# A change to a kernel

A Trainium2 kernel in Tile. Each change is traced through the code before it is run; then its result is given, and at the end why.

## The inputs

From the reference program:

~~~python
D_MODEL = 1024
BATCH = 1
SEQ = 1024
DEPTH = 2
GRID_W = 64
CTX_LEN = 256
N_EVEN = (DEPTH + 1) // 2
N_ODD = DEPTH // 2
EPS = 1e-6
CHUNK = 64
HA = 8
DKA = 64
DVA = 64
WA = HA * DVA
HB = 8
PB = 64
D_INNER = HB * PB
N_GROUPS = 2
D_STATE = 128
CONV_W = 5
XBC_DIM = D_INNER + 2 * N_GROUPS * D_STATE
REC_SPLITS = (HA * DKA, HA * DKA, HA * DKA, WA, WA, D_INNER, D_INNER, N_GROUPS * D_STATE, N_GROUPS * D_STATE, HB, HB)
IN_COLS = 3 * HA * DKA + 2 * WA + 2 * D_INNER + 2 * N_GROUPS * D_STATE + 2 * HB
H_C = 8
NOPE = 128
ROPE = 64
VH = 128
Q_LORA = 384
KV_LORA = 256
ROPE_THETA = 10000.0
Q_BLOCK = 128
ATTN_SCALE = 1.0 / math.sqrt(NOPE + ROPE)
N_EXPERTS = 16
EXPERT_FF = 1024
CAP_FACTOR = 2
kernel_name = 'hybrid_hgrn2_ssd_mla_ecmoe_diffusion'
~~~

The reference program's inputs, by name, type and shape:

~~~text
x: float32 [1, 1024, 1024]
c: float32 [1, 1024]
ctx: float32 [1, 256, 1024]
c_ctx: float32 [1024]
w_mod: float32 [2, 1024, 6144]
b_mod: float32 [2, 6144]
norm_mix: float32 [2, 1024]
norm_ffn: float32 [2, 1024]
norm_out: float32 [1024]
w_in: float32 [1, 1024, 4112]
w_out_rec: float32 [1, 1024, 1024]
conv_w: float32 [1, 5, 1024]
conv_b: float32 [1, 1024]
lb_gamma: float32 [2, 2, 512]
dt_bias: float32 [1, 2, 8]
a_log: float32 [1, 2, 8]
d_skip: float32 [1, 8]
hgrn_norm: float32 [1, 512]
mamba_norm: float32 [1, 512]
w_dq: float32 [1, 1024, 384]
q_norm: float32 [1, 384]
w_uq: float32 [1, 384, 1536]
w_dkv: float32 [1, 1024, 256]
kv_norm: float32 [1, 256]
w_ukv: float32 [1, 256, 2048]
w_kr: float32 [1, 1024, 64]
w_o: float32 [1, 1024, 1024]
w_router: float32 [2, 1024, 16]
w_gate: float32 [2, 16, 1024, 1024]
w_up: float32 [2, 16, 1024, 1024]
w_down: float32 [2, 16, 1024, 1024]
~~~

## The kernel

This version passes the check below. Parts that the changes do not touch are left out, as marked.

~~~python
import math
from contextlib import ExitStack
import numpy as np
import concourse.bass as bass
import concourse.tile as tile
from concourse import mybir
from concourse.masks import make_identity
F32 = mybir.dt.float32
F32R = mybir.dt.float32r
I32 = mybir.dt.int32
U32 = mybir.dt.uint32
U8 = mybir.dt.uint8
AF = mybir.ActivationFunctionType
OP = mybir.AluOpType
AX = mybir.AxisListType
PSUM = bass.MemoryType.PSUM
D = 1024
KT = 8
TC = 256
TL = 1024
T = TC + TL
NT = T // 128
EPS = 1e-6
NE = 16
GROUPS = ((0, 256), (256, 512), (768, 512))
class Kernel:
    def __init__(self, tc, io, out, scratch):
        self.tc, self.nc, self.io, self.out = tc, tc.nc, io, out
# ... lines 29 to 31 left out
    def mm3(self, out, a, b, first, last, skip=False):
        mm = self.nc.tensor.matmul
        mm(out, a[0], b[0], start=first, stop=False, skip_group_check=skip)
        mm(out, a[0], b[1], start=False, stop=False, skip_group_check=skip)
        mm(out, a[1], b[0], start=False, stop=last, skip_group_check=skip)
    def split(self, hi, lo, src):
        self.nc.scalar.activation(hi, src, AF.Copy)
        self.nc.vector.tensor_sub(lo, src, hi)
# ... lines 40 to 46 left out
    def constants(self):
        nc, io = self.nc, self.io
        c = self.c = self.ctx.enter_context(self.tc.tile_pool(name="consts", bufs=1))
        self.ident = c.tile([128, 128], F32, name="ident")
# ... lines 51 to 57 stand in the diff
        self.mods = self.scratch("mods", [2, 2, 6 * D])
        jp = c.tile([128, 128], F32, name="jp")
        nc.gpsimd.iota(jp, pattern=[[1, 128]], base=0, channel_multiplier=-1,
# ... lines 61 to 66 left out
    def layer0_constants(self, pool, psum):
        nc, io = self.nc, self.io
# ... lines 69 to 72 left out
        p = psum.tile([128, 512], F32, name="tp", tag="tp")
# ... lines 74 to 84 left out
        self.lb = pool.tile([128, 3, 8], F32, name="lb")
# ... lines 86 to 88 left out
    def ssd_constants(self, pool):
        nc, io = self.nc, self.io
        def mask(name, op):
            m = pool.tile([128, 128], F32, name=name)
            nc.vector.tensor_scalar(m, self.jp, 0.0, None, op0=op)
            return m
        self.le = mask("m_le", OP.is_ge)
        self.ge = mask("m_ge", OP.is_le)
        self.gt = mask("m_gt", OP.is_lt)
        self.lt = mask("m_lt", OP.is_gt)
        self.offd = mask("m_offd", OP.not_equal)
        self.ones = pool.tile([128, 128], F32, name="ones")
        nc.vector.memset(self.ones, 1.0)
        self.dtb = self.row_bcast(pool, "dtb", io["dt_bias"], 16)
        self.alog = self.row_bcast(pool, "alog", io["a_log"], 16)
        self.dsk = self.row_bcast(pool, "dsk", io["d_skip"], 8)
        self.mbn = self.row_bcast(pool, "mbn", io["mamba_norm"], 512)
    def gla_constants(self, pool):
        nc, io = self.nc, self.io
        self.amask = []
        for name, op in (("am_f", OP.is_ge), ("am_b", OP.is_le)):
            m = pool.tile([128, 128], F32, name=name)
            nc.vector.tensor_scalar(m, self.jp, 0.0, None, op0=op)
            nc.vector.memset(m[0:64, 64:128], 0.0)
            nc.vector.memset(m[64:128, 0:64], 0.0)
            for r in (32, 96):
                nc.vector.memset(m[r:r + 32, r - 32:r], 1.0 if op == OP.is_ge else 0.0)
            self.amask.append(m.rearrange("p (c t) -> p c t", c=2)[:, None, :, :].to_broadcast([128, 2, 2, 64]))
        self.zero = pool.tile([128, 32], F32, name="zero")
        nc.vector.memset(self.zero, 0.0)
        self.reset = pool.tile([128, T], F32, name="reset")
        nc.vector.memset(self.reset, 1.0)
        nc.vector.memset(self.reset[:, 0:T:64], 0.0)
        self.hgn = self.row_bcast(pool, "hgn", io["hgrn_norm"], 512)
    def mod_inputs(self, pool, psum):
        nc, io = self.nc, self.io
        cc = pool.tile([48, 128], F32, name="cc")
        nc.sync.dma_start(cc[0:8, :], io["c"].rearrange("b (k p) -> (b k) p", p=128))
        nc.sync.dma_start(cc[8:16, :], io["c_ctx"].rearrange("(k p) -> k p", p=128))
        nc.sync.dma_start(cc[16:32, :], io["norm_mix"].rearrange("l (k p) -> (l k) p", p=128))
        nc.sync.dma_start(cc[32:48, :], io["norm_ffn"].rearrange("l (k p) -> (l k) p", p=128))
        p = psum.tile([128, 512], F32, name="tp", tag="tp")
        nc.tensor.transpose(p[:, :48], cc, self.ident[:48, :48])
        nc.vector.memset(self.sT, 0.0)
# ... lines 133 to 169 stand in the diff
            xs = []
            n = len(tiles)
            ss = pool.tile([128, n], F32, name="ss", bufs=2)
# ... lines 173 to 181 left out
            for k in range(KT):
                p = psum.tile([128, 512], F32, name="tp", tag=ptag, bufs=2)
# ... lines 184 to 188 left out
                nc.vector.tensor_scalar(a[:, :w], p[:, :w], self.G[l][:, i, k:k + 1],
                                        self.modT[l][:, 8 * i + k:8 * i + k + 1], op0=OP.mult, op1=OP.add)
                self.split(ahi[:, k, o], alo[:, k, o], a[:, :w])
    def load_x0(self, x, t):
# ... lines 193 to 232 stand in the diff
        nc.scalar.activation(u, u, AF.Exp, scale=-1.0)
        nc.vector.tensor_scalar(w1, u, 1.0, None, op0=OP.add)
# ... lines 235 to 244 left out
        self.la = pool.tile(n16, F32, name="la")
# ... lines 246 to 253 left out
        ps = psum.tile([128, 2, 512], F32, name="sA", tag="sA")[:, 0]
# ... lines 255 to 257 left out
        self.ex = pool.tile([128, 3, 2, NT, 8], F32, name="ex")
        nc.scalar.activation(self.ex.rearrange("p a d t h -> p (a d t h)"), ps[:, :480], AF.Exp)
        for d in range(2):
            nc.vector.tensor_mul(self.ex[:, 1, d], self.ex[:, 1, d], dt[:, :, 8 * d:8 * d + 8])
# ... lines 262 to 272 stand in the diff
            ps = psum.tile([128, 512], F32, name="mm", tag="mm")
            for k in range(KT):
                self.mm3(ps[:, :n], (hi[:, k, :], lo[:, k, :]),
                         (self.ahi[:, k, o:o + n], self.alo[:, k, o:o + n]), k == 0, k == KT - 1)
            evac(o, n, ps[:, :n])
    def slot(self, name, n=T):
        t = self.slots.tile([128, T + 8], F32, name=name, tag="slot", bufs=self.nslots)
        return t[:, :n]
    def conv_col(self, wp, psum, ct):
        nc = self.nc
        u = self.slot(f"cu{ct}", T + 8)
        for lo_, hi_ in ((0, 2), (258, 262), (1286, 1288)):
            nc.vector.memset(u[:, lo_:hi_], 0.0)
        def evac(o, n, p):
            s = 2 + o if o == 0 else 6 + o
            nc.scalar.activation(u[:, s:s + n], p, AF.Copy)
        self.project_t(wp, psum, 3072 + 128 * ct, evac)
        y = self.slot(f"cy{ct}", T + 8)
        w = lambda j: self.colp[:, 8 * j + ct:8 * j + ct + 1]
        n = T + 4
        nc.vector.tensor_scalar(y[:, :n], u[:, 0:n], w(0), None, op0=OP.mult)
        for j in range(1, 5):
            nc.vector.scalar_tensor_tensor(y[:, :n], u[:, j:j + n], w(j), y[:, :n], op0=OP.mult, op1=OP.add)
        c = self.slot(f"cc{ct}")
        b = self.colp[:, 40 + ct:41 + ct]
# ... lines 298 to 392 stand in the diff
                nc.vector.tensor_mul(yf[:, :256], yf[:, :256], z[:, :256])
                nc.vector.tensor_mul(yf[:, 256:], y, z[:, 256:])
                ss = work.tile([128, 1], F32, name="yss", bufs=2)
                nc.scalar.activation(z, yf, AF.Square, accum_out=ss)
# ... lines 397 to 477 stand in the diff
                hi_ = slice(lo_.start + 32, lo_.start + 64)
                both = slice(lo_.start, hi_.stop)
# ... lines 480 to 484 left out
                for h in range(2):
                    ch = slice(64 * h, 64 * h + 64)
                    for col, n, d, to in parts:
                        nc.tensor.matmul(p[32 * j:32 * j + 32, h, col:col + n],
                                         self.zero[ch, :] if d is None else res[d][0][ch, so],
                                         res[d or 0][1][ch, to], start=True, stop=True, skip_group_check=True)
            am = [work.tile([128, 2, 2, 64], F32, name=f"am{d}", bufs=2) for d in range(2)]
# ... lines 492 to 500 stand in the diff
                ops = []
                for half in range(2):
                    n = 2 * blk + half
# ... lines 504 to 519 stand in the diff
        nc.vector.tensor_mul(g, g, self.hgn[:, None, 128 * c:128 * c + 128].to_broadcast([128, NT, 128]))
        nc.vector.tensor_mul(oh, oh, r.rearrange("p (t h) -> p t h", h=2)[:, :, :, None].to_broadcast([128, NT, 2, 64]))
# ... lines 522 to 524 left out
    def row_const(self, pool, name, src, bufs=1, parts=128):
# ... lines 526 to 528 left out
    def out_weights(self, pool, w):
        hi = pool.tile([128, KT, D], F32R, name="owh")
        lo = pool.tile([128, KT, D], F32R, name="owl")
        for k in range(KT):
            raw = pool.tile([128, D], F32, name="owr", bufs=2)
# ... lines 534 to 554 left out
        ss = pool.tile([128, 1], F32, name="rss", bufs=2)
        nc.scalar.activation(h, xm, AF.Square, accum_out=ss)
# ... lines 557 to 564 left out
        for half in range(2):
            p = psum.tile([128, 512], F32, name="tp", tag="tp", bufs=2)
# ... lines 567 to 620 left out
        raw = ring.tile(shape, F32, name="wc", tag="wc", bufs=self.nraw)
        nc.sync.dma_start(raw, src)
        hi = pool.tile(shape, F32R, name="wch", tag="wch", bufs=self.nsplit)
        lo = pool.tile(shape, F32R, name="wcl", tag="wcl", bufs=self.nsplit)
# ... lines 625 to 627 left out
        nc, io = self.nc, self.io
        two = len(routes) == 2
        rows = [xs[0], xs[1].rearrange("t (j f) -> (t j) f", j=4) if two else None]
        wg, wu, wd = io["w_gate"][l], io["w_up"][l], io["w_down"][l]
        tp = lambda: psum.tile([128, 512], F32, name="tp", tag="tp", bufs=2)
# ... lines 633 to 743 left out
    def tail(self, l, w_out, fetch, streams):
        tc, nc, io = self.tc, self.nc, self.io
        with tc.tile_pool(name=f"m{l}c", bufs=1, reuse_waits="tile") as mc, \
                tc.tile_pool(name=f"m{l}r", bufs=1, reuse_waits="tile") as ring:
            aff = [mc.tile([NE, n], F32, name=f"aff{n}") for n in (TL, TC)[:len(streams)]]
            with tc.tile_pool(name=f"m{l}m", bufs=1, reuse_waits="tile") as pool, \
                    tc.tile_pool(name=f"m{l}p", bufs=1, space=PSUM, reuse_waits="tile") as psum:
# ... lines 751 to 773 left out
            with tc.tile_pool(name=f"m{l}x", bufs=1, reuse_waits="tile") as pool, \
                    tc.tile_pool(name=f"m{l}q", bufs=1, space=PSUM, reuse_waits="tile") as psum:
# ... lines 776 to 789 left out
        for half in range(2):
            p = psum.tile([128, 512], F32, name="tp", tag="tp", bufs=2)
# ... lines 792 to 820 left out
    def split_weight(self, pool, name, src, shape, bufs=1, view=None):
        raw = pool.tile(shape, F32, name=name + "r", bufs=bufs)
        dst = raw if view is None else view(raw)
        for k in range(shape[1]):
            self.nc.sync.dma_start(dst[:, k], src[:, k])
        hi = pool.tile(shape, F32R, name=name + "h", bufs=bufs)
        lo = pool.tile(shape, F32R, name=name + "l", bufs=bufs)
# ... lines 828 to 830 left out
        nc, io = self.nc, self.io
# ... lines 832 to 868 left out
        ss = pool.tile([128, 2], F32, name="lss", bufs=2)
# ... lines 870 to 884 left out
        p = psum.tile([128, 512], F32, name="tp", tag="tp", bufs=2)
# ... lines 886 to 896 left out
        p = psum.tile([128, 512], F32, name="tp", tag="tp", bufs=2)
# ... lines 898 to 900 left out
        p = psum.tile([128, 512], F32, name="qr", tag="qr", bufs=1)
        for k in range(3):
            self.mm3(p, (cqt[0][:, k, lo_], cqt[1][:, k, lo_]), (wqr[0][:, k, :], wqr[1][:, k, :]), k == 0, k == 2)
        qr = pool.tile([128, 8, 64], F32, name="qr", bufs=2)
# ... lines 905 to 907 left out
        nc, io = self.nc, self.io
        cqt, ckt, krs = lat
        scale = 1.0 / math.sqrt(192.0)
        wkv = io["w_ukv"][0].rearrange("(k p) (h c) -> p k h c", p=128, c=256)
        wuq = io["w_uq"][0].rearrange("(k p) (h c) -> p k h c", p=128, c=192)
        tp = lambda: psum.tile([128, 512], F32, name="tp", tag="tp", bufs=2)
# ... lines 914 to 986 left out
                    o = pool.tile([128, 256], F32, name="oh", bufs=2)
                    nc.scalar.activation(o, p[:, :256], AF.Copy)
                    nc.gpsimd.dma_start(self.od[h, :, 256 * qp:256 * qp + 256], o)
    def layer1(self):
        tc = self.tc
        with tc.tile_pool(name="l1c", bufs=1, reuse_waits="tile") as pc:
            cqt = [pc.tile([128, 3, TL], F32R, name=f"cqt{j}") for j in range(2)]
            ckt = [pc.tile([128, 2, T], F32R, name=f"ckt{j}") for j in range(2)]
            krs = pc.tile([128, T], F32R, name="krs")
# ... lines 996 to 1002 stand in the diff
                self.attention(lat, pool, psum)
    def final_norm(self):
        nc = self.nc
        with self.tc.tile_pool(name="fin", bufs=1, reuse_waits="tile") as pool:
            g = self.row_const(pool, "no", self.io["norm_out"])
            for t in range(8):
# ... lines 1009 to 1012 left out
                ss = pool.tile([128, 1], F32, name="fss", bufs=4)
# ... lines 1014 to 1037 left out
    def _layer0(self, stop):
        tc, nc = self.tc, self.nc
        self.igz = self.scratch("igz", [4, 128, NT, 384])
        self.y0 = self.scratch("y0", [T, 256])
        self.ocat = self.scratch("ocat", [T, D])
        with tc.tile_pool(name="l0a", bufs=1) as pa, \
                tc.tile_pool(name="l0ps", bufs=1, space=PSUM) as psum:
            class PS:
                def tile(_, shape, dt, name=None, tag=None, bufs=2):
                    return psum.tile(shape, dt, name=name, tag=tag, bufs=2)
            ps = PS()
# ... lines 1049 to 1077 stand in the diff
    ang = np.stack([pos // 64, pos % 64], 1).astype(np.float32)[:, :, None] * inv
    return np.concatenate([np.cos(ang).reshape(TL, 32), np.sin(ang).reshape(TL, 32)], 1).astype(np.float32)
# ... lines 1080 to 1082 left out
def kernel(**inputs):
# ... lines 1084 to 1086 left out
    arrays, io = {}, {}
    for name in _INS:
        a = np.ascontiguousarray(inputs[name])
        arrays[f"in_{name}"] = a
        io[name] = nc.dram_tensor(f"in_{name}", a.shape, mybir.dt.from_np(a.dtype), kind="ExternalInput").ap()
    arrays["rope"] = rope_table()
    io["rope"] = nc.dram_tensor("rope", (TL, 64), F32, kind="ExternalInput").ap()
    out = nc.dram_tensor("out", (1, TL, D), F32, kind="ExternalOutput").ap()
    with tile.TileContext(nc) as tc:
        Kernel(tc, io, out, lambda name, shape, dt=F32: tc.dram_tile(shape, dt, name=name)).build()
    r = _run(nc, [arrays], core_ids=[0])
    return r.results[0]["out"]
~~~

## The check

Each version is built for the chip and then run in the instruction-level simulator with its race detector on. The run must end, and the outputs must be finite and agree with the reference within bounds. A version can fail by a data race, a semaphore race, a deadlock, NaN or inf, wrong values, a read of memory that it has not written, or a refusal by the build. The simulator fills memory that was never written with NaN and refuses most reads of bytes that still belong to an earlier tile. Tile gives a tile its slot at its first write; tiles of one tag take their slots in the order in which the code first writes them, while other ready work may be reordered; a deadlock over slots is found when the kernel is built. The race detector takes semaphore waits and drains, with what follows from them, as order. Queue order serves between TensorE's matmuls and transposes, except in the row-tile case below; on another engine it does not order a compute instruction's write after an earlier compute instruction's read, whatever the distance. It also counts as data races, when nothing orders them, two engines on one PSUM bank and 32-partition quadrant, reads included; two matmuls from different row tiles of one tiling mode into one bank and quadrant; and two Pool instructions in which different Q7 cores both read or both write the same 16 partitions, the cores being counted from each operand's start partition. A wait on an engine's compute instruction covers its earlier compute instructions. Most reads of SBUF or PSUM bytes last written under another tensor's name are refused, padding included.

## Change 1, to the kernel above

~~~diff
--- before.py
+++ after.py
@@ -51,7 +51,7 @@
         make_identity(nc, self.ident)
         self.mhalf = c.tile([128, 32], F32, name="mhalf")
         nc.vector.memset(self.mhalf, -0.5)
-        self.modT = [c.tile([128, 96], F32, name=f"modT{l}") for l in range(2)]
+        self.modT = [c.tile([128, 32], F32, name=f"modT{l}") for l in range(2)]
         self.G = [c.tile([128, 2, 8], F32, name=f"G{l}") for l in range(2)]
         self.gnT = c.tile([128, 32], F32, name="gnT")
         self.sT = c.tile([128, KT, 32], F32, name="sT")
@@ -133,37 +133,35 @@
         for i in range(2):
             nc.scalar.activation(self.sT[:, :, i], p[:, 8 * i:8 * i + 8], AF.Silu)
         nc.vector.tensor_copy(self.gnT, p[:, 16:48])
-    def mod_round(self, l, r, pool, psum, ptag):
+    def mod_round(self, l, r, pool, psum, ptag, wtile=None, column=False):
         nc, io = self.nc, self.io
         ps = psum.tile([128, 2, 512], F32, name="mod", tag=ptag)[:, 0]
-        bm = pool.tile([128, 512], F32, name="bm", bufs=2)
+        bm = pool.tile([128, 512], F32, name="bm", bufs=1)
         b = io["b_mod"]
         nc.gpsimd.dma_start(bm, bass.AP(tensor=b.tensor, offset=b.offset + l * 6 * D + 2048 * r,
                                         ap=[[512, 4], [0, 32], [1, 512]]))
         for k in range(KT):
-            w = pool.tile([128, 2048], F32, name="wm", bufs=3)
+            w = wtile() if wtile else pool.tile([128, 2048], F32, name="wm", bufs=3)
             nc.sync.dma_start(w, io["w_mod"][l, 128 * k:128 * k + 128, 2048 * r:2048 * r + 2048])
             for j in range(4):
                 nc.tensor.matmul(ps[32 * j:32 * j + 32, :], self.sT[:, k, :], w[:, 512 * j:512 * j + 512],
                                  start=(k == 0), stop=(k == KT - 1), skip_group_check=True)
-        mv = pool.tile([128, 512], F32, name="mv", bufs=2)
+        mv = pool.tile([128, 512], F32, name="mv", bufs=1)
         nc.vector.tensor_add(mv, ps, bm)
         for i in range(2):
             dst = self.mods[l, i, 2048 * r:2048 * r + 2048].rearrange("(j f) -> j f", f=512)
-            (nc.sync if r == 0 else nc.gpsimd).dma_start(dst, mv[i::32, :])
-    def mod_columns(self, l, pool, psum, first, ptag="tp"):
-        nc = self.nc
-        n = 2 if first else 6
-        mr = pool.tile([96, 128], F32, name="mr", bufs=1)
-        for v in range(n):
-            src = self.mods[l, :, D * v:D * v + D].rearrange("i (k p) -> i k p", p=128)
-            nc.sync.dma_start(mr[16 * v:16 * v + 16, :], src)
-        p = psum.tile([128, 512], F32, name="tp", tag=ptag)
-        nc.tensor.transpose(p[:, :16 * n], mr[:16 * n, :], self.ident[:16 * n, :16 * n])
-        nc.vector.tensor_copy(self.modT[l][:, :16 * n], p[:, :16 * n])
-        for i in range(2):
-            nc.vector.scalar_tensor_tensor(self.G[l][:, i, :], self.modT[l][:, 16 + 8 * i:24 + 8 * i], 1.0,
-                                           self.gnT[:, 8 * l:8 * l + 8], op0=OP.add, op1=OP.mult)
+            nc.gpsimd.dma_start(dst, mv[i::32, :])
+        if column:
+            p = psum.tile([128, 512], F32, name="tp", tag="tp", bufs=2)
+            for c in range(4):
+                nc.tensor.transpose(p[:, 128 * c:128 * c + 128], mv[:, 128 * c:128 * c + 128], self.ident)
+            src = p.rearrange("p (c j r) -> p j c r", c=4, r=32)
+            dst = self.modT[l].rearrange("p (v i j c) -> p v i j c", v=2, i=2, c=4)
+            for i in range(2):
+                for v in range(2):
+                    nc.vector.tensor_copy(dst[:, v, i], src[:, 2 * v:2 * v + 2, :, i])
+                nc.vector.scalar_tensor_tensor(self.G[l][:, i, :], self.modT[l][:, 16 + 8 * i:24 + 8 * i], 1.0,
+                                               self.gnT[:, 8 * l:8 * l + 8], op0=OP.add, op1=OP.mult)
     def a_transposed(self, l, groups, load, pool, psum, ahi, alo, ptag="tp", base=0):
         nc = self.nc
         for i, tiles in groups:
@@ -193,40 +191,42 @@
         src = self.io["ctx"][0, 128 * t:128 * t + 128, :] if t < 2 else \
             self.io["x"][0, 128 * (t - 2):128 * (t - 2) + 128, :]
         self.nc.sync.dma_start(x, src)
-    def token_major(self, pool, psum):
-        nc, io = self.nc, self.io
-        w_in = io["w_in"][0].rearrange("(k p) n -> p k n", p=128)
-        for c in range(4):
-            hi = pool.tile([128, KT, 388], F32R, name="whi", bufs=2)
-            lo = pool.tile([128, KT, 388], F32R, name="wlo", bufs=2)
-            for q in range(4):
-                raw = pool.tile([128, 2, 388], F32, name="wraw", bufs=3)
-                ks = slice(2 * q, 2 * q + 2)
-                for j, base in enumerate((1536, 2048, 2560)):
-                    nc.sync.dma_start(raw[:, :, 128 * j:128 * j + 128],
-                                      w_in[:, ks, base + 128 * c:base + 128 * c + 128])
-                nc.sync.dma_start(raw[:, :, 384:388], w_in[:, ks, 4096 + 4 * c:4100 + 4 * c])
-                self.split(hi[:, ks, :], lo[:, ks, :], raw)
-            for t in range(NT):
-                ps = psum.tile([128, 512], F32, name="mm", tag="mm")
-                o = slice(128 * t, 128 * t + 128)
-                for k in range(KT):
-                    self.mm3(ps[:, :388], (self.ahi[:, k, o], self.alo[:, k, o]), (hi[:, k, :], lo[:, k, :]),
-                             k == 0, k == KT - 1)
-                tm = pool.tile([128, 384], F32, name="tm", bufs=3)
-                sg = pool.tile([128, 128], F32, name="sgz", bufs=3)
-                nc.scalar.activation(tm[:, 0:128], ps[:, 0:128], AF.Copy)
-                nc.scalar.activation(tm[:, 128:256], ps[:, 128:256], AF.Sigmoid)
-                nc.scalar.activation(sg, ps[:, 256:384], AF.Sigmoid)
-                nc.vector.tensor_mul(tm[:, 256:384], ps[:, 256:384], sg)
-                nc.vector.tensor_copy(self.dt[:, t, 4 * c:4 * c + 4], ps[:, 384:388])
-                nc.gpsimd.dma_start(self.igz[c, :, t, :].rearrange("p (j f) -> p j f", j=3),
-                                    tm.rearrange("p (j f) -> p j f", j=3))
+    def wslot(self, wp, n, dt=F32R):
+        return wp.tile([128, n], dt, name="w", tag="w", bufs=4)
+    def token_major(self, kind, half, wp, psum):
+        nc = self.nc
+        w_in = self.io["w_in"][0].rearrange("(k p) n -> p k n", p=128)
+        j = "igz".index(kind)
+        col = 1536 + 512 * j + 256 * half
+        n = 264 if kind == "z" else 256
+        hi = self.wslot(wp, KT * 264).rearrange("p (k n) -> p k n", n=264)[:, :, :n]
+        lo = self.wslot(wp, KT * 264).rearrange("p (k n) -> p k n", n=264)[:, :, :n]
+        for q in range(4):
+            raw = wp.tile([128, 2, 264], F32, name="wraw", bufs=2)
+            ks = slice(2 * q, 2 * q + 2)
+            nc.sync.dma_start(raw[:, :, :256], w_in[:, ks, col:col + 256])
+            if kind == "z":
+                nc.sync.dma_start(raw[:, :, 256:264], w_in[:, ks, 4096 + 8 * half:4104 + 8 * half])
+            self.split(hi[:, ks, :], lo[:, ks, :], raw[:, :, :n])
+        for t in range(NT):
+            ps = psum.tile([128, 512], F32, name="mm", tag="mm")
+            o = slice(128 * t, 128 * t + 128)
+            for k in range(KT):
+                self.mm3(ps[:, :n], (self.ahi[:, k, o], self.alo[:, k, o]), (hi[:, k, :], lo[:, k, :]),
+                         k == 0, k == KT - 1)
+            tm = wp.tile([128, 256], F32, name="tm", bufs=2)
+            nc.scalar.activation(tm, ps[:, :256], AF.Copy if kind == "i" else AF.Sigmoid)
+            if kind == "z":
+                nc.vector.tensor_mul(tm, ps[:, :256], tm)
+                nc.vector.tensor_copy(self.dt[:, t, 8 * half:8 * half + 8], ps[:, 256:264])
+            nc.gpsimd.dma_start(self.igz[2 * half:2 * half + 2, :, t, 128 * j:128 * j + 128]
+                                .rearrange("c p n -> p c n"), tm.rearrange("p (c n) -> p c n", c=2))
     def step_sizes(self, pool, work, psum):
         nc = self.nc
         n16 = [128, NT, 16]
         dt = self.dt
-        w = lambda name: work.tile(n16, F32, name=name)
+        tmp = self.slot("sp").rearrange("p (j t h) -> p j t h", t=NT, h=16)
+        w = lambda name: tmp[:, ("sp_u", "sp_w", "sp_d", "sp_l", "sp_r").index(name)]
         nc.vector.tensor_add(dt, dt, self.dtb[:, None, :].to_broadcast(n16))
         u, w1, d, l, r = w("sp_u"), w("sp_w"), w("sp_d"), w("sp_l"), w("sp_r")
         nc.scalar.activation(u, dt, AF.Abs)
@@ -262,11 +262,11 @@
     def project_t(self, wp, psum, col, evac):
         nc = self.nc
         w_in = self.io["w_in"][0].rearrange("(k p) n -> p k n", p=128)
-        hi = wp.tile([128, KT, 128], F32R, name="chi", bufs=2)
-        lo = wp.tile([128, KT, 128], F32R, name="clo", bufs=2)
-        for q in range(4):
-            raw = wp.tile([128, 2, 128], F32, name="craw", bufs=4)
-            ks = slice(2 * q, 2 * q + 2)
+        w = self.wslot(wp, 2 * KT * 128).rearrange("p (j k n) -> p j k n", j=2, n=128)
+        hi, lo = w[:, 0], w[:, 1]
+        for q in range(2):
+            raw = wp.tile([128, 4, 128], F32, name="craw", tag="wraw", bufs=2)
+            ks = slice(4 * q, 4 * q + 4)
             nc.sync.dma_start(raw, w_in[:, ks, col:col + 128])
             self.split(hi[:, ks, :], lo[:, ks, :], raw)
         for o, n in GROUPS:
@@ -298,95 +298,110 @@
         nc.scalar.activation(c[:, 0:TC], y[:, 0:TC], AF.Silu, bias=b)
         nc.scalar.activation(c[:, TC:], y[:, TC + 4:T + 4], AF.Silu, bias=b)
         return c
-    def ssd_group(self, g, wp, work, psum):
-        nc = self.nc
+    def ssd_columns(self, g, wp, psum):
+        ct = self.conv_col(wp, psum, 6 + g)
         bt = self.conv_col(wp, psum, 4 + g)
-        ct = self.conv_col(wp, psum, 6 + g)
-        xt = [self.conv_col(wp, psum, 2 * g + j) for j in range(2)]
+        return ct, bt, [self.conv_col(wp, psum, 2 * g + j) for j in range(2)]
+    def ssd_turn(self, cols, psum):
+        nc = self.nc
+        ct, bt, xt = cols
         btok = self.slot("btok").rearrange("p (t n) -> p t n", n=128)
         xtok = [self.slot(f"xtok{j}").rearrange("p (t n) -> p t n", n=256) for j in range(2)]
-        for t0 in range(0, NT, 4):
-            n = min(4, NT - t0)
-            p = psum.tile([128, 512], F32, name="tp", tag="tp")
-            for j in range(n):
-                nc.tensor.transpose(p[:, 128 * j:128 * j + 128], bt[:, 128 * (t0 + j):128 * (t0 + j) + 128], self.ident)
-            nc.scalar.activation(btok[:, t0:t0 + n, :], p[:, :128 * n].rearrange("p (t n) -> p t n", n=128), AF.Copy)
-        x_of = lambda b: xtok[b // 5][:, b % 5, :]
         for b in range(NT):
             p = psum.tile([128, 512], F32, name="tp", tag="tp")
-            for j in range(2):
-                nc.tensor.transpose(p[:, 128 * j:128 * j + 128], xt[j][:, 128 * b:128 * b + 128], self.ident)
-            nc.scalar.activation(x_of(b), p[:, :256], AF.Copy)
+            o = slice(128 * b, 128 * b + 128)
+            for j, src in enumerate((*xt, bt)):
+                nc.tensor.transpose(p[:, 128 * j:128 * j + 128], src[:, o], self.ident)
+            nc.scalar.activation(xtok[b // 5][:, b % 5, :], p[:, :256], AF.Copy)
+            nc.scalar.activation(btok[:, b, :], p[:, 256:384], AF.Copy)
+        return ct, bt, btok, xtok
+    def ssd_scan(self, g, cols, work, psum):
+        nc = self.nc
+        ct, bt, btok, xtok = cols
+        x_of = lambda b: xtok[b // 5][:, b % 5, :]
         hs = slice(4 * g, 4 * g + 4)
         h64 = lambda ap: ap.rearrange("p (h v) -> p h v", v=64)
+        head = lambda ap: ap[:, :, None].to_broadcast([128, 4, 64])
+        two = lambda: psum.tile([128, 2, 512], F32, name="sA", tag="sA")
+        def gained(d, b, p):
+            xw = work.tile([128, 256], F32, name="xw", bufs=2)
+            nc.vector.tensor_mul(h64(xw), h64(x_of(b)), head(self.ex[:, 1, d, b, hs]))
+            nc.tensor.matmul(p, btok[:, b, :], xw, start=True, stop=True)
         def update(d, b, s_in, s_out, p):
-            xw = work.tile([128, 256], F32, name="xw", bufs=3)
-            nc.vector.tensor_mul(h64(xw), h64(x_of(b)), self.ex[:, 1, d, b, hs][:, :, None].to_broadcast([128, 4, 64]))
-            nc.tensor.matmul(p[:, :256], btok[:, b, :], xw, start=True, stop=True)
             if s_in is None:
-                nc.vector.tensor_copy(s_out, p[:, :256])
+                nc.vector.tensor_copy(s_out, p)
                 return
-            tmp = work.tile([128, 256], F32, name="stmp", bufs=2)
-            nc.vector.tensor_mul(h64(tmp), h64(s_in), self.ex[:, 2, d, b, hs][:, :, None].to_broadcast([128, 4, 64]))
-            nc.vector.tensor_add(s_out, tmp, p[:, :256])
+            nc.vector.tensor_mul(h64(s_out), h64(s_in), head(self.ex[:, 2, d, b, hs]))
+            nc.vector.tensor_add(s_out, s_out, p)
         sb = [self.slot(f"sb{j}").rearrange("p (t n) -> p t n", n=256) for j in range(2)]
         sb_of = lambda b: sb[b // 5][:, b % 5, :]
         order = [1, 0] + list(range(9, 1, -1))
-        for j in range(NT - 1):
-            b, nb = order[j], order[j + 1]
-            update(1, b, sb_of(b) if j else None, sb_of(nb),
-                   psum.tile([128, 2, 512], F32, name="sA", tag="sA")[:, 0])
-        s = None
-        for b in range(NT):
+        for j0 in range(0, NT - 1, 3):
+            part = [(j, order[j]) for j in range(j0, j0 + 3)]
+            p = two()
+            ps = (p[:, 0, 0:256], p[:, 0, 256:512], p[:, 1, 0:256])
+            for (j, b), q in zip(part, ps):
+                gained(1, b, q)
+            for (j, b), q in zip(part, ps):
+                update(1, b, sb_of(b) if j else None, sb_of(order[j + 1]), q)
+        def kernel_of(b):
             o = slice(128 * b, 128 * b + 128)
-            p1 = psum.tile([128, 2, 512], F32, name="sA", tag="sA")
-            pd, py, p = p1[:, 0], p1[:, 1, 0:256], p1[:, 1, 256:512]
-            nc.tensor.matmul(p[:, :128], bt[:, o], ct[:, o], start=True, stop=True)
+            p = two()
+            pd, pc = p[:, 0], p[:, 1, 0:128]
+            nc.tensor.matmul(pc, bt[:, o], ct[:, o], start=True, stop=True)
             cb = work.tile([128, 128], F32, name="cb", bufs=2)
-            nc.vector.tensor_mul(cb, p[:, :128], self.offd)
+            nc.vector.tensor_mul(cb, pc, self.offd)
             dg = work.tile([128, 1], F32, name="dg", bufs=2)
             jk = work.tile([128, 128], F32, name="jk", bufs=1)
-            nc.vector.scalar_tensor_tensor(jk, p[:, :128], 1.0, self.ident, op0=OP.mult, op1=OP.mult, accum_out=dg)
+            nc.vector.scalar_tensor_tensor(jk, pc, 1.0, self.ident, op0=OP.mult, op1=OP.mult, accum_out=dg)
             co = work.tile([128, 4], F32, name="co", bufs=2)
             nc.vector.scalar_tensor_tensor(co, self.dt2[:, b, hs], dg, self.dsk[:, hs], op0=OP.mult, op1=OP.add)
             for h in range(4):
                 for d, (lm, wm) in enumerate(((self.gt, self.le), (self.lt, self.ge))):
                     q = 8 * d + 4 * g + h
-                    L = work.tile([128, 128], F32, name="L", bufs=4)
-                    nc.vector.tensor_scalar(L, lm, self.la[:, b, q:q + 1], None, op0=OP.mult)
+                    L = work.tile([128, 128], F32, name="L", bufs=6)
+                    nc.scalar.activation(L, lm, AF.Copy, scale=self.la[:, b, q:q + 1])
                     nc.vector.scalar_tensor_tensor(L, self.ident, self.lndt[:, b, q:q + 1], L, op0=OP.mult, op1=OP.add)
                     nc.tensor.matmul(pd[:, 128 * h:128 * h + 128], L, wm, start=(d == 0), stop=(d == 1))
             m = work.tile([128, 4, 128], F32, name="m", bufs=2)
             nc.scalar.activation(m, pd.rearrange("p (h t) -> p h t", t=128), AF.Exp)
             nc.vector.tensor_mul(m, m, cb[:, None, :].to_broadcast([128, 4, 128]))
+            return m, co
+        s = None
+        nxt = kernel_of(0)
+        for b in range(NT):
+            o = slice(128 * b, 128 * b + 128)
+            m, co = nxt
+            if b + 1 < NT:
+                nxt = kernel_of(b + 1)
+            p = two()
+            py, pu = p[:, 1, 0:256], p[:, 1, 256:512]
+            st = (s, sb_of(b) if b != 1 else None)
+            for d in range(2):
+                if st[d] is not None:
+                    nc.tensor.matmul(p[:, 0, 256 * d:256 * d + 256], ct[:, o], st[d], start=True, stop=True)
+            if b < NT - 1:
+                gained(0, b, pu)
             for h in range(4):
                 nc.tensor.matmul(py[:, 64 * h:64 * h + 64], m[:, h, :], x_of(b)[:, 64 * h:64 * h + 64],
                                  start=True, stop=True)
-            y = work.tile([128, 256], F32, name="y", bufs=2)
-            nc.vector.tensor_mul(h64(y), h64(x_of(b)), co[:, :, None].to_broadcast([128, 4, 64]))
-            nc.vector.tensor_add(y, y, py)
-            p2 = psum.tile([128, 2, 512], F32, name="sA", tag="sA")
-            st = (s, sb_of(b) if b != 1 else None)
-            if any(a is not None for a in st):
-                pi = p2[:, 0]
-                for d in range(2):
-                    if st[d] is not None:
-                        nc.tensor.matmul(pi[:, 256 * d:256 * d + 256], ct[:, o], st[d], start=True, stop=True)
-                for d in range(2):
-                    if st[d] is not None:
-                        w = work.tile([128, 256], F32, name="yw", bufs=2)
-                        nc.vector.tensor_mul(h64(w), h64(pi[:, 256 * d:256 * d + 256]),
-                                             self.ex[:, 0, d, b, hs][:, :, None].to_broadcast([128, 4, 64]))
-                        nc.vector.tensor_add(y, y, w)
             if b < NT - 1:
                 s2 = work.tile([128, 256], F32, name="sf", bufs=2)
-                update(0, b, s, s2, p2[:, 1])
+                update(0, b, s, s2, pu)
                 s = s2
+            y = work.tile([128, 256], F32, name="y", bufs=2)
+            nc.vector.tensor_mul(h64(y), h64(x_of(b)), head(co))
+            nc.vector.tensor_add(y, y, py)
+            for d in range(2):
+                if st[d] is not None:
+                    w = work.tile([128, 256], F32, name="yw", bufs=2)
+                    nc.vector.tensor_mul(h64(w), h64(p[:, 0, 256 * d:256 * d + 256]), head(self.ex[:, 0, d, b, hs]))
+                    nc.vector.tensor_add(y, y, w)
             if g == 0:
                 nc.gpsimd.dma_start(self.y0[o, :], y)
             else:
-                yf = work.tile([128, 512], F32, name="yf", bufs=2)
-                z = work.tile([128, 512], F32, name="z", bufs=2)
+                yf = work.tile([128, 512], F32, name="yf", bufs=1)
+                z = work.tile([128, 512], F32, name="z", bufs=1)
                 nc.sync.dma_start(yf[:, :256], self.y0[o, :])
                 nc.sync.dma_start(z.rearrange("p (c n) -> p c n", n=128),
                                   self.igz[:, :, b, 256:384].rearrange("c p n -> p c n"))
@@ -397,81 +412,92 @@
                 r = self.rstd(work, ss, 1, 512)
                 nc.vector.scalar_tensor_tensor(yf, yf, r, self.mbn, op0=OP.mult, op1=OP.mult)
                 nc.gpsimd.dma_start(self.ocat[o, 512:1024], yf)
-    def gla_pair(self, c, wp, work, psum):
-        nc = self.nc
-        v = self.slot("v").rearrange("p (t n) -> p t n", n=128)
-        nc.sync.dma_start(v, self.igz[c, :, :, 0:128])
+    def gla_columns(self, c, wp, psum):
+        nc = self.nc
         q = self.slot("q")
         def evac_q(o, n, p):
-            s = work.tile([128, 512], F32, name="qs", bufs=2)
-            nc.scalar.activation(s[:, :n], p, AF.Sigmoid)
-            nc.vector.tensor_mul(q[:, o:o + n], p, s[:, :n])
+            nc.scalar.activation(q[:, o:o + n], p, AF.Sigmoid)
+            nc.vector.tensor_mul(q[:, o:o + n], p, q[:, o:o + n])
         self.project_t(wp, psum, 128 * c, evac_q)
-        res = []
-        c64 = lambda ap: ap.rearrange("p (n t) -> p n t", t=64)
+        ks = []
         for d in range(2):
             k = self.slot(f"k{d}")
             self.project_t(wp, psum, 512 * (d + 1) + 128 * c,
                            lambda o, n, p, k=k: nc.scalar.activation(k[:, o:o + n], p, AF.Sigmoid))
+            ks.append(k)
+        return q, ks
+    def gla_gates(self, c, q, ks, work):
+        nc = self.nc
+        c64 = lambda ap: ap.rearrange("p (n t) -> p n t", t=64)
+        res = []
+        for d, k in enumerate(ks):
             lb = lambda j: self.lb[:, j, 4 * d + c:4 * d + c + 1]
-            la = self.slot(f"la{d}")
-            nc.scalar.activation(la, k, AF.Ln, scale=lb(1), bias=lb(0))
+            b = self.slot(f"b{d}")
+            nc.scalar.activation(b, k, AF.Ln, scale=lb(1), bias=lb(0))
             nc.vector.tensor_scalar(k, k, lb(2), lb(1), op0=OP.mult, op1=OP.add)
-            b = la
             if d == 0:
-                nc.vector.tensor_tensor_scan(b, self.reset, la, 0.0, op0=OP.mult, op1=OP.add)
+                nc.vector.tensor_tensor_scan(b, self.reset, b, 0.0, op0=OP.mult, op1=OP.add)
                 ref, last = 32, 63
             else:
-                nc.vector.tensor_tensor_scan(b[:, ::-1], self.reset, la[:, ::-1], 0.0, op0=OP.mult, op1=OP.add)
+                nc.vector.tensor_tensor_scan(b[:, ::-1], self.reset, b[:, ::-1], 0.0, op0=OP.mult, op1=OP.add)
                 ref, last = 31, 0
+            ga = work.tile([128, 3, 20], F32, name=f"ga{d}", bufs=2)
             br = work.tile([128, 20], F32, name="br", bufs=2)
             nc.vector.tensor_copy(br, b[:, ref:T:64])
-            ga = work.tile([128, 3, 20], F32, name="ga", bufs=2)
             nc.vector.tensor_sub(ga[:, 0], b[:, last:T:64], br)
             nc.vector.tensor_copy(ga[:, 1], b[:, last:T:64])
             nc.vector.tensor_copy(ga[:, 2], br)
             nc.scalar.activation(ga, ga, AF.Exp)
             nc.vector.tensor_sub(c64(b), c64(b), br[:, :, None].to_broadcast([128, 20, 64]))
-            e = self.slot(f"e{d}")
-            nc.scalar.activation(e, b, AF.Exp, scale=-1.0)
-            nc.vector.tensor_mul(k, k, e)
+            for o, n in GROUPS:
+                e = work.tile([128, 512], F32, name="e", bufs=2)
+                nc.scalar.activation(e[:, :n], b[:, o:o + n], AF.Exp, scale=-1.0)
+                nc.vector.tensor_mul(k[:, o:o + n], k[:, o:o + n], e[:, :n])
             nc.scalar.activation(b, b, AF.Exp)
             nc.vector.tensor_mul(b, b, q)
-            qi = self.slot(f"qi{d}")
-            nc.vector.tensor_mul(c64(qi), c64(b), ga[:, 2, :, None].to_broadcast([128, 20, 64]))
-            kt = self.slot(f"kt{d}").rearrange("p (t n) -> p t n", n=128)
-            for t0 in range(0, NT, 4):
-                n = min(4, NT - t0)
-                p = psum.tile([128, 512], F32, name="tp", tag="tp")
-                for j in range(n):
-                    nc.tensor.transpose(p[:, 128 * j:128 * j + 128], k[:, 128 * (t0 + j):128 * (t0 + j) + 128],
-                                        self.ident)
-                nc.scalar.activation(kt[:, t0:t0 + n, :], p[:, :128 * n].rearrange("p (t n) -> p t n", n=128), AF.Copy)
-            ts = c64(self.slot(f"ts{d}"))
-            order = list(range(20)) if d == 0 else [3, 2, 1, 0] + list(range(19, 3, -1))
-            for j0 in range(0, 19, 10):
-                part = order[j0:min(j0 + 10, 19)]
-                p = psum.tile([128, 2, 512], F32, name="sA", tag="sA")
-                for j, n in enumerate(part):
-                    ro = slice(64 * (n % 2), 64 * (n % 2) + 64)
-                    for h in range(2):
-                        ch = slice(64 * h, 64 * h + 64)
-                        nc.tensor.matmul(p[ch, n % 2, 64 * (j // 2):64 * (j // 2) + 64], kt[ro, n // 2, ch], v[ro, n // 2, ch],
-                                         start=True, stop=True)
-                for j, n in enumerate(part):
-                    u = p[:, n % 2, 64 * (j // 2):64 * (j // 2) + 64]
-                    nxt = ts[:, order[j0 + j + 1], :]
-                    if j0 + j == 0:
-                        nc.vector.tensor_scalar(nxt, u, ga[:, 0, n:n + 1], None, op0=OP.mult)
-                    else:
-                        w = work.tile([128, 64], F32, name="vacc", bufs=3)
-                        nc.vector.tensor_scalar(w, u, ga[:, 0, n:n + 1], None, op0=OP.mult)
-                        nc.vector.scalar_tensor_tensor(nxt, ts[:, n, :], ga[:, 1, n:n + 1], w,
-                                                       op0=OP.mult, op1=OP.add)
-            res.append((k, b, ts, qi))
+            res.append((k, b, ga))
+        return res
+    def gla_states(self, d, k, ga, v, work, psum):
+        nc = self.nc
+        ts = self.slot(f"ts{d}").rearrange("p (n t) -> p n t", t=64)
+        order = list(range(20)) if d == 0 else [3, 2, 1, 0] + list(range(19, 3, -1))
+        s = None
+        for j0 in range(0, 20, 8):
+            part = order[j0:min(j0 + 8, 19)]
+            blocks = sorted({n // 2 for n in order[j0:j0 + 8]})
+            pt = psum.tile([128, 512], F32, name="tp", tag="tp")
+            for j, blk in enumerate(blocks):
+                nc.tensor.transpose(pt[:, 128 * j:128 * j + 128], k[:, 128 * blk:128 * blk + 128], self.ident)
+            kt = work.tile([128, 4, 128], F32, name="kt", bufs=2)
+            m = len(blocks)
+            nc.scalar.activation(kt[:, :m, :], pt[:, :128 * m].rearrange("p (t n) -> p t n", n=128), AF.Copy)
+            p = psum.tile([128, 2, 512], F32, name="sA", tag="sA")
+            at = lambda n: p[:, n % 2, 64 * blocks.index(n // 2):64 * blocks.index(n // 2) + 64]
+            for n in part:
+                ro = slice(64 * (n % 2), 64 * (n % 2) + 64)
+                for h in range(2):
+                    ch = slice(64 * h, 64 * h + 64)
+                    nc.tensor.matmul(at(n)[ch], kt[ro, blocks.index(n // 2), ch], v[ro, n // 2, ch],
+                                     start=True, stop=True)
+            for j, n in enumerate(part):
+                nxt = order[j0 + j + 1]
+                w = work.tile([128, 64], F32, name="vw", bufs=3)
+                nc.scalar.activation(w, at(n), AF.Copy, scale=ga[:, 0, n:n + 1])
+                if s is not None:
+                    s2 = work.tile([128, 64], F32, name=f"vs{d}", bufs=2)
+                    nc.vector.scalar_tensor_tensor(s2, s, ga[:, 1, n:n + 1], w, op0=OP.mult, op1=OP.add)
+                    s = s2
+                else:
+                    s = w
+                nc.vector.tensor_scalar(ts[:, nxt, :], s, ga[:, 2, nxt:nxt + 1], None, op0=OP.mult)
+        return ts
+    def gla_scan(self, c, res, wp, work, psum):
+        nc = self.nc
+        v = self.slot("v").rearrange("p (t n) -> p t n", n=128)
+        nc.sync.dma_start(v, self.igz[c, :, :, 0:128])
+        res = [(k, b, self.gla_states(d, k, ga, v, work, psum)) for d, (k, b, ga) in enumerate(res)]
         oh = self.slot("oh").rearrange("p (t h v) -> p t h v", h=2, v=64)
-        for blk in range(NT):
-            o = slice(128 * blk, 128 * blk + 128)
+        def scores(blk):
             p = psum.tile([128, 2, 512], F32, name="sA", tag="sA")
             for j in range(4):
                 lo_ = slice(128 * blk + 64 * (j // 2), 128 * blk + 64 * (j // 2) + 32)
@@ -492,9 +518,13 @@
             for d in range(2):
                 nc.vector.tensor_mul(am[d], p[:, :, None, 64 * d:64 * d + 64].to_broadcast([128, 2, 2, 64]),
                                      self.amask[d])
-            a = am[0]
-            nc.vector.tensor_add(a, am[0], am[1])
-            a = a.rearrange("p h c t -> p h (c t)")
+            nc.vector.tensor_add(am[0], am[0], am[1])
+            return p, am[0].rearrange("p h c t -> p h (c t)")
+        nxt = scores(0)
+        for blk in range(NT):
+            p, a = nxt
+            if blk + 1 < NT:
+                nxt = scores(blk + 1)
             po = p[:, :, 128:192]
             for h in range(2):
                 ch = slice(64 * h, 64 * h + 64)
@@ -504,16 +534,17 @@
                     for d, first in ((0, 0), (1, 3)):
                         if n != first:
                             ops.append((po[64 * half:64 * half + 64, h, :],
-                                        res[d][3][ch, 64 * n:64 * n + 64], res[d][2][ch, n, :]))
+                                        res[d][1][ch, 64 * n:64 * n + 64], res[d][2][ch, n, :]))
                 nc.tensor.matmul(po[:, h, :], a[:, h, :], v[:, blk, ch], start=True, stop=not ops,
                                  skip_group_check=True)
                 for j, (out, l, r) in enumerate(ops):
                     nc.tensor.matmul(out, l, r, start=False, stop=(j == len(ops) - 1), skip_group_check=True)
             nc.scalar.activation(oh[:, blk], po, AF.Copy)
-        sq = self.slot("sq").rearrange("p (t h v) -> p t h v", h=2, v=64)
-        nc.scalar.activation(sq, oh, AF.Square)
         ss = work.tile([128, NT, 2], F32, name="oss", bufs=1)
-        nc.vector.tensor_reduce(ss, sq, AX.X, OP.add)
+        for t0 in range(0, NT, 5):
+            sq = work.tile([128, 5, 2, 64], F32, name="sq", bufs=1)
+            nc.scalar.activation(sq, oh[:, t0:t0 + 5], AF.Square)
+            nc.vector.tensor_reduce(ss[:, t0:t0 + 5], sq, AX.X, OP.add)
         r = self.rstd(work, ss.rearrange("p t h -> p (t h)"), 20, 64)
         g = self.slot("g").rearrange("p (t n) -> p t n", n=128)
         nc.sync.dma_start(g, self.igz[c, :, :, 128:256])
@@ -996,7 +1027,6 @@
             lat = (cqt, ckt, krs)
             with tc.tile_pool(name="l1a", bufs=1, reuse_waits="tile") as pool, \
                     tc.tile_pool(name="l1p", bufs=1, space=PSUM, reuse_waits="tile") as psum:
-                self.mod_columns(1, pool, psum, False, "qr")
                 self.latents(lat, pool, psum)
             with tc.tile_pool(name="l1h", bufs=1, reuse_waits="tile") as pool, \
                     tc.tile_pool(name="l1s", bufs=1, space=PSUM, reuse_waits="tile") as psum:
@@ -1049,29 +1079,40 @@
             self.ahi = pa.tile([128, KT, T], F32R, name="ahi")
             self.alo = pa.tile([128, KT, T], F32R, name="alo")
             self.dt = pa.tile([128, NT, 16], F32, name="dt")
-            with tc.tile_pool(name="l0b", bufs=1) as pb:
-                self.mod_inputs(pb, ps)
-                self.mod_round(0, 0, pb, ps, "sA")
-                self.mod_columns(0, pb, ps, True)
-                self.a_transposed(0, [(1, [0, 1]), (0, [2, 3, 4, 5]), (0, [6, 7, 8, 9])], self.load_x0,
-                                  pb, ps, self.ahi, self.alo)
-                self.token_major(pb, ps)
-                for l, r in ((0, 1), (0, 2), (1, 0), (1, 1), (1, 2)):
-                    self.mod_round(l, r, pb, ps, "sA")
-            with tc.tile_pool(name="l0c", bufs=1, reuse_waits="tile") as pc, \
-                    tc.tile_pool(name="l0w", bufs=1, reuse_waits="tile") as wp, \
-                    tc.tile_pool(name="l0s", bufs=1, reuse_waits="tile") as self.slots:
-                self.nslots = 11
-                self.layer0_constants(pc, ps)
-                with tc.tile_pool(name="l0ssd", bufs=1, reuse_waits="tile") as work:
-                    self.ssd_constants(work)
-                    self.step_sizes(work, work, ps)
-                    for g in range(2):
-                        self.ssd_group(g, wp, work, ps)
-                with tc.tile_pool(name="l0gla", bufs=1, reuse_waits="tile") as work:
-                    self.gla_constants(work)
-                    for c in range(4):
-                        self.gla_pair(c, wp, work, ps)
+            with tc.tile_pool(name="l0w", bufs=1) as wp:
+                with tc.tile_pool(name="l0b", bufs=1) as pb:
+                    self.mod_inputs(pb, ps)
+                    self.mod_round(0, 0, pb, ps, "sA", column=True)
+                    self.a_transposed(0, [(1, [0, 1]), (0, [2, 3, 4, 5]), (0, [6, 7, 8, 9])], self.load_x0,
+                                      pb, ps, self.ahi, self.alo)
+                with tc.tile_pool(name="l0c", bufs=1, reuse_waits="tile") as pc, \
+                        tc.tile_pool(name="l0s", bufs=1, reuse_waits="tile") as self.slots:
+                    self.nslots = 10
+                    tm = lambda kind, half: self.token_major(kind, half, wp, ps)
+                    self.layer0_constants(pc, ps)
+                    tm("z", 0)
+                    tm("z", 1)
+                    with tc.tile_pool(name="l0ssd", bufs=1, reuse_waits="tile") as work:
+                        self.ssd_constants(work)
+                        self.step_sizes(work, work, ps)
+                        cols = self.ssd_columns(0, wp, ps)
+                        self.ssd_scan(0, self.ssd_turn(cols, ps), work, ps)
+                        tm("g", 0)
+                        cols = self.ssd_columns(1, wp, ps)
+                        tm("g", 1)
+                        self.ssd_scan(1, self.ssd_turn(cols, ps), work, ps)
+                        tm("i", 0)
+                        tm("i", 1)
+                    with tc.tile_pool(name="l0gla", bufs=1, reuse_waits="tile") as work:
+                        self.gla_constants(work)
+                        cols = self.gla_columns(0, wp, ps)
+                        for c in range(4):
+                            res = self.gla_gates(c, *cols, work)
+                            cols = self.gla_columns(c + 1, wp, ps) if c < 3 else None
+                            self.gla_scan(c, res, wp, work, ps)
+                        wtile = lambda: self.wslot(wp, 2048, F32)
+                        for l, r in ((0, 1), (0, 2), (1, 0), (1, 1), (1, 2)):
+                            self.mod_round(l, r, work, ps, "sA", wtile, column=(l == 1 and r == 0))
 def rope_table():
     pos = np.arange(TL)
     inv = (np.float32(10000.0) ** (-np.arange(16, dtype=np.float32) / np.float32(16))).astype(np.float32)
~~~

### Trace

1. Hunks, in order.
- `constants`: `modT` shrinks from 96 to 32 columns.
- `mod_round`: optional `wtile`, `bm` and `mv` at bufs=1, all stores on gpsimd; with `column`, four transposes of `mv` into a "tp" bank fill `modT` and `G`. `mod_columns` is removed.
- `token_major`: one kind and half per call, four "w" slots, `wraw` and `tm` at bufs=2.
- `step_sizes`: temporaries move into one slot "sp".
- `project_t`: one "w" slot for hi and lo, `craw` under tag "wraw".
- SSD: split into columns, turn and scan, with `kernel_of(b+1)` issued ahead; PSUM tag "sA".
- GLA: split into columns, gates, states and scan. The slots `e`, `qi`, `kt` and `sq` go, and `scores(blk+1)` is issued ahead.
- `layer1`: the `mod_columns` call goes.
- `_layer0`: `nslots` 11 becomes 10, token-major rounds are interleaved, and `gla_columns(c + 1)` precedes `gla_scan(c)`.

2. `modT` layout. `dst` is "p (v i j c)" with v=2, i=2, c=4, so j=2 and the column is 16v+8i+4j+c. In `mv`, partition 32J+i and column 128c+p hold vector element 512J+128c+p. After transpose c, that value is at column 128c+32J+i of `p`. `src[:, 2*v:2*v+2, :, i]` takes J=2v+j, that is k=4j+c of vector v. `a_transposed` reads `modT[l][:, 8*i+k]` for v=0, and `G` reads 16+8i for v=1. Both agree. Each `G` write follows both copies for its i.

3. Does the transpose read unwritten `mv` rows? `sT` is memset to 0 over all 32 columns, so the four matmuls write all 128 partitions of `ps`. `bm` is filled by a `[[512,4],[0,32],[1,512]]` source. Closed. The gpsimd store of `mv` and the next round's write are a tile release, which Tile guards.

4. PSUM banks. "mm" takes 2 banks, "tp" 2, and "sA" two tiles of 2 banks, so 8 in all. In `gla_states`, `at(n)` picks bank n%2 and `kt[ro]` picks the row tile by n%2, so different row tiles write different banks. For d=1, `order[0:8]` is 3,2,1,0,19,18,17,16 with blocks 0,1,8,9. The third trip has part 7,6,5 and blocks 2,3. `blocks.index` stays below 4. Every `ts[:, nxt]` is written except the first chunk's, and the scan skips `n != first` for 0 and 3. Closed.

5. Does dropping `qi` change the values? Formerly the decay exp(br), `ga[:, 2]`, multiplied the query. Now `ts` is multiplied by `ga[:, 2, nxt]`, on the same channel partition and for the same chunk that reads it. The product is the same, and the carried state `s` is kept unscaled in `vw`/`vs`. Closed.

6. SSD lookahead. For trip b, `kernel_of(b+1)` takes one "sA" tile, which is read by the vector ops and the Exp and then dies; `two()` takes the other. `m` and `co` have bufs=2, for b and b+1. `sf` with bufs=2 holds `s` and `s2`. `order` in parts of 3 covers j=0..8, with three disjoint column ranges. No cycle. The weight tag "w" needs at most two live tiles per call out of 4.

7. SSD slots. At the last column 3 finished columns plus cu and cy, then cy and cc, are live, so 5. In `ssd_turn`: ct, bt, xt0, xt1, btok, xtok0, xtok1, so 7. In `ssd_scan`: ct, bt, btok, xtok0, xtok1, sb0, sb1, so 7. "sp" is 5 × 160 = 800 of 1280 columns. Ten are enough here.

8. GLA slots, c=0. `gla_columns(0)` makes q, k0, k1. `gla_gates(0)` makes b0 and b1; its last read of q is `nc.vector.tensor_mul(b, b, q)` for d=1. After that q is free, and k0, k1, b0, b1 stay, since `res.append((k, b, ga))`. That is 4.
`cols = self.gla_columns(c + 1, wp, ps) if c < 3 else None` then makes q', k0', k1', all needed by `gla_gates(1)`, which is written after `gla_scan(0)`. That is 7.
`gla_scan(0)` makes v (8), ts0 (9) and ts1 (10), then `oh`, first written at `nc.scalar.activation(oh[:, blk], po, AF.Copy)` with blk=0. That would be the eleventh, with `self.nslots = 10`.

9. Can one of the ten be released before `oh` is written?
- k0, k1: `scores(blk)` reads `res[d][0][ch, so]` for every block up to 9.
- b0, b1: read by `scores` as `res[d or 0][1]`, and by the loop as `res[d][1]`, up to block 9.
- ts0, ts1: read as `res[d][2][ch, n, :]` up to chunk 19.
- v: read by `v[:, blk, ch]` up to block 9.
- q', k0', k1': last read in `gla_gates(1)`, whose Ln writes the new slot b0' before anything else. That first write comes after `oh` in the tag's order.

10. Could reordering finish the `scores` calls early and free k0 and k1? `scores` takes an "sA" tile, and `PS.tile` forces bufs=2. Before the first `oh` write, `scores(0)` and `scores(1)` hold both. Block 0's tile holds `po = p[:, :, 128:192]`, whose reader is exactly the blocked write into `oh`. So `scores(2)` cannot get its bank pair, and k0, k1, b0, b1 stay held to the end of the scan. ts and v wait on evacuations of the same kind. The cycle is closed: `oh` waits for a slot, every slot waits for an instruction after `oh`'s first write.

11. Is one of the eleven perhaps not a slot tile? `slot` gives `tag="slot", bufs=self.nslots` to every name, and all eleven come from `self.slot`. The passing code with 11 slots ran one pair at a time and did not hold the next pair's three columns. Only c=3, with `cols = None`, would fit in ten.

12. Space. Known parts: `ahi`+`alo` 81920, `dt` 640, "l0w" 33792+4224+2048 = 40064, slots 10 × 5152 = 51520; together 174144 bytes. The SSD and GLA work pools come to about 30 KB each, against roughly 38 KB left before constants. Lines of `layer0_constants`, `constants` and `rstd` are left out, so the total cannot be formed. Nothing printed shows an overflow.

13. Ranking. No printed fault precedes the slot shortage. It holds on every schedule, because first writes in a tag follow code order, and it would be found when the kernel is built. The forecast is a deadlock at the first write of `oh` in `gla_scan(0)`, with space as a lesser risk because of the unseen constants.

Verdict before the run: it deadlocks (chance of passing: 5 in 100).

### Result

The version deadlocked.

~~~text
DeadlockException: Deadlock detected!
Tile bm_9252 (needed by I-9253, InstDMACopy from kernel.py::141) is waiting for a slot of tag 'bm' (without tag= or offset=, a tile's tag is its name) of pool 'l0gla' (bufs=1); all of that tag's slots are held by bm_9197.
Tile craw_7516 (needed by I-7517, InstDMACopy from kernel.py::270) is waiting for a slot of tag 'wraw' of pool 'l0w' (bufs=2); all of that tag's slots are held by craw_7428, craw_7432.
Tile w_7427 (needed by I-7430, InstActivation from kernel.py::38) is waiting for a slot of tag 'w' (without tag= or offset=, a tile's tag is its name) of pool 'l0w' (bufs=4); all of that tag's slots are held by w_6249, w_6340, w_6428, w_7336.
Tile mm_6312 (needed by I-6313, InstMatmult from kernel.py::34) is waiting for a slot of tag 'mm' (without tag= or offset=, a tile's tag is its name) of pool 'l0ps' (bufs=2); all of that tag's slots are held by mm_6258, mm_6285.
Tile sA_5816 (needed by I-5817, InstMatmult from kernel.py::514) is waiting for a slot of tag 'sA' (without tag= or offset=, a tile's tag is its name) of pool 'l0ps' (bufs=2); all of that tag's slots are held by sA_5739, sA_5773.
Tile oh_5738 (needed by I-5815, InstActivation from kernel.py::542) is waiting for a slot of tag 'slot' of pool 'l0s' (bufs=10); all of that tag's slots are held by b0_5115, b1_5138, k0_4939, k0_5252, k1_5027, k1_5340, q_5161, ts0_5430, ts1_5584, v_5428.
If the tiles on a line above must be live at the same time, raise bufs= for their tag or give some of them another tag.
  line 1136, in kernel: with tile.TileContext(nc) as tc:
~~~

## Trying a fix

Steps 8 to 10 found it: `oh_5738` is the eleventh tile; the ten holders include next-pair `q_5161`, `k0_5252`, `k1_5340`. `sA_5816` and the `mm`, `w`, `craw`, `bm` lines follow. `oh` can replace `v` block by block; an eleventh slot would cost 5152 bytes.

~~~diff
--- before.py
+++ after.py
@@ -497,5 +497,5 @@
         nc.sync.dma_start(v, self.igz[c, :, :, 0:128])
         res = [(k, b, self.gla_states(d, k, ga, v, work, psum)) for d, (k, b, ga) in enumerate(res)]
-        oh = self.slot("oh").rearrange("p (t h v) -> p t h v", h=2, v=64)
+        oh = v.rearrange("p t (h v) -> p t h v", h=2)
         def scores(blk):
             p = psum.tile([128, 2, 512], F32, name="sA", tag="sA")
~~~

The peak falls to ten, and the first evacuation asks for no slot. Both `gla_states` calls read `v` earlier, and `v[:, blk, ch]` feeds only block `blk`, whose `po` is evacuated afterwards, so Tile can order each overwrite after its reads. Column order matches the old `oh`. `g` waits for scan slots, which now release. Space is unchanged. The left-out closing lines likely only scale and store `oh`; a hidden space or race fault remains possible. Chance of passing: 85 in 100.

The patched version passed the check.

The run confirms that the build finishes and the check holds with `oh` laid over `v`; it was not run on a chip. The patch cures the fault: the scan's demand is ten slots, with prefetch and `nslots` kept. It gives up `v`'s release ahead of `oh`. The loop's own read of a block of `v` already came before that block's evacuation through `po`; the reads of the block in `gla_states` that feed other blocks' states are an added order, which Tile keeps. The forecast guessed at the left-out closing lines. No printed place shows the same slip.

## Why change 1 failed

The rule is in the stated check: tiles of one tag get their slots in the code's order of first writes, so a tile that finds every slot held can only wait for uses that do not themselves wait for it.

Before the change, `gla_pair` ran one pair at a time. At the first write of `oh`, `v` and both directions' k, b, ts and qi made nine, and `oh` the tenth of eleven slots.

On a chip. The build stops while the instructions are being ordered, so no program exists and nothing reaches a chip.

The trace in hindsight. Steps 8 to 10 decided it: seven tiles held before the scan, three more made in it, and both "sA" tiles taken so that `scores(2)` cannot run.

One detail of step 9 is false: of the next pair's tiles, only q' is last read in `gla_gates(1)`. `res.append((k, b, ga))` carries k0' and k1' on to `gla_scan(1)`, where `gla_states` and `scores` still read them. They are held even longer than the step says, so its conclusion stands.

Step 12 could not form the space total because constants are left out. The patched version keeps the change's pools and slots and gets through the build, so space was not a second fault. It also passes the check with the code of steps 2 to 7 unedited, which agrees with their closings.

To carry over. When a change computes the next iteration's tiles ahead of the present one, or lowers the shared tag's bufs, count the tiles still live at each new first write under that tag, the prefetched ones included. Where they fill the slots, check whether the uses that would release one wait for that write, directly or through another held tile such as one in PSUM.
